# A change to a kernel

A Trainium2 kernel in Tile. Each change is traced through the code before it is run; then its result is given, and at the end why.

## The inputs

From the reference program:

~~~python
D_MODEL = 1024
BATCH = 1
SEQ = 1024
DEPTH = 1
CHUNK = 64
N_META = 16
META_PAD = CHUNK - N_META
A_HEADS = 6
A_DK = 64
A_DV = 64
A_WIDTH = A_HEADS * A_DV
B_HEADS = 6
B_HEADDIM = 64
B_WIDTH = B_HEADS * B_HEADDIM
B_GROUPS = 2
B_DSTATE = 128
B_CONV = 4
B_CONV_DIM = B_WIDTH + 2 * B_GROUPS * B_DSTATE
C_GROUPS = 16
C_GROUP_CH = 16
C_WIDTH = C_GROUPS * C_GROUP_CH
C_STATE = 64
D_MIX = A_WIDTH + B_WIDTH + C_WIDTH
D_FF = 4 * D_MODEL
SPLITS = (A_WIDTH, A_WIDTH, A_WIDTH, A_WIDTH, B_WIDTH, B_CONV_DIM, B_HEADS, C_WIDTH)
D_IN = sum(SPLITS)
ALPHA = (2 * DEPTH) ** 0.25
BETA = (8 * DEPTH) ** -0.25
LN_EPS = 1e-5
RMS_EPS = 1e-6
S5_MAX_RE = -1e-4
kernel_name = 'hybrid_hgrn2_ssd_s5_deepnorm'
_first_inputs = setup_inputs
_narrow_inputs = setup_inputs
~~~

The reference program's inputs, by name, type and shape:

~~~text
x: float32 [1, 1024, 1024]
meta_tokens: float32 [16, 1024]
w_in: float32 [1, 1024, 3078]
hgrn_lb_logits: float32 [1, 384]
hgrn_norm_w: float32 [1, 64]
m2_conv_w: float32 [1, 4, 896]
m2_conv_b: float32 [1, 896]
m2_dt_bias: float32 [1, 6]
m2_a_log: float32 [1, 6]
m2_d: float32 [1, 6]
m2_norm_w: float32 [1, 384]
s5_a_re: float32 [1, 16, 64]
s5_a_im: float32 [1, 16, 64]
s5_log_dt: float32 [1, 16]
s5_b_re: float32 [1, 16, 64, 16]
s5_b_im: float32 [1, 16, 64, 16]
s5_c_re: float32 [1, 16, 16, 64]
s5_c_im: float32 [1, 16, 16, 64]
s5_d: float32 [1, 256]
s5_glu_w: float32 [1, 256, 256]
s5_glu_b: float32 [1, 256]
w_out: float32 [1, 1024, 1024]
ln1_g: float32 [1, 1024]
ln1_b: float32 [1, 1024]
w_mlp_in: float32 [1, 1024, 4096]
w_mlp_out: float32 [1, 4096, 1024]
ln2_g: float32 [1, 1024]
ln2_b: float32 [1, 1024]
~~~

## The kernel

This version passes the check below. Parts that the changes do not touch are left out, as marked.

~~~python
from contextlib import ExitStack
import concourse.bass as bass
import concourse.tile as tile
from concourse import mybir
from concourse._compat import with_exitstack
F32 = mybir.dt.float32
F32R = mybir.dt.float32r
I32 = mybir.dt.int32
AF = mybir.ActivationFunctionType
ALU = mybir.AluOpType
AX = mybir.AxisListType
PSUM = bass.MemoryType.PSUM
DRAM = bass.MemoryType.DRAM
D = 1024
SEQ = 1024
META = 16
NPRE = 4
T = SEQ + META
KD = D // 128
DFF = 4096
ALPHA = 2.0 ** 0.25
LN_EPS = 1e-5
RMS_EPS = 1e-6
S5_MAX_RE = -1e-4
NCH = SEQ // 128
SL = 8
SJ = T // SL
MAGIC = 1.5 * 2.0 ** 23
TWO_PI = 6.283185307179586
GELU_C = 0.7978845608028654
_PACK = [("convw", 28), ("convb", 7), ("lbl", 3), ("hnw", 1), ("s5d", 2), ("glub", 2),
         ("are", 8), ("aim", 8), ("ldt", 8), ("bre", 128), ("bim", 128), ("cre", 128), ("cim", 128),
         ("dtb", 6), ("alog", 6), ("md", 6), ("mnw", 384)]
POFF = {}
# ... lines 35 to 38 left out
NPACK = _o
HALF = SEQ // 2
TB3 = [(0, 264), (264, 264), (META + HALF, HALF)]
TB2 = [(META, HALF), (META + HALF, HALF)]
def two_pi_parts():
    import math
    parts, rest = [], TWO_PI
    for _ in range(3):
        e = math.floor(math.log2(rest))
        q = 2.0 ** (e - 7)
        c = math.floor(rest / q) * q
        parts.append(c)
        rest -= c
    parts.append(rest)
    return parts
@with_exitstack
def tile_trunk(ctx, tc, xT, x_tok, w_vdt, w_ch, w_out, w_mi, w_mo, glu_w, pack, kconst,
               ln_gb, out, dbg=None):
    nc = tc.nc
    V, S, G, PE = nc.vector, nc.scalar, nc.gpsimd, nc.tensor
    dbg = dbg or {}
    def dump(name, ap):
        if name in dbg:
            nc.sync.dma_start(out=dbg[name], in_=ap)
    def tt(e, out, a, b, op):
        e.tensor_tensor(out=out, in0=a, in1=b, op=op)
    def mul(e, out, a, b):
        e.tensor_tensor(out=out, in0=a, in1=b, op=ALU.mult)
    def add(e, out, a, b):
        e.tensor_tensor(out=out, in0=a, in1=b, op=ALU.add)
    def sub(e, out, a, b):
        e.tensor_tensor(out=out, in0=a, in1=b, op=ALU.subtract)
    def stt(out, a, s, b, op0, op1):
        V.scalar_tensor_tensor(out=out, in0=a, scalar=s, in1=b, op0=op0, op1=op1)
    def ts(e, out, a, s1, s2=None, op0=ALU.mult, op1=None):
        if s2 is None:
            e.tensor_scalar(out=out, in0=a, scalar1=s1, scalar2=None, op0=op0)
        else:
            e.tensor_scalar(out=out, in0=a, scalar1=s1, scalar2=s2, op0=op0, op1=op1)
    def split(hi, lo, src, e=V):
        S.copy(hi, src)
        sub(e, lo, src, hi.bitcast(F32))
    def scale(out, src, col):
        S.activation(out=out, in_=src, func=AF.Identity, scale=col)
    def mm3(out, wh, wl, xh, xl, start, stop, **kw):
        PE.matmul(out, wh, xh, start=start, stop=False, **kw)
        PE.matmul(out, wh, xl, start=False, stop=False, **kw)
        PE.matmul(out, wl, xh, start=False, stop=stop, **kw)
    const = ctx.enter_context(tc.tile_pool(name="const", bufs=1))
    small = ctx.enter_context(tc.tile_pool(name="small", bufs=2))
    dram = ctx.enter_context(tc.tile_pool(name="dram", bufs=1, space=DRAM))
    sgp = ctx.enter_context(tc.tile_pool(name="sig", bufs=3, side="right"))
    cmx = ExitStack()
    cm = cmx.enter_context(tc.tile_pool(name="cm", bufs=1, side="right"))
    pk = cm.tile([128, NPACK], F32, name="pk")
    ident = const.tile([128, 128], F32, name="ident")
    kc = cm.tile([128, 706], F32, name="kc")
    def pc(name, *dims):
        o, w = POFF[name]
        a = pk[:, o:o + w]
        if dims:
            a = a.rearrange("p (a b) -> p a b", a=dims[0])
        return a
# ... lines 102 to 107 left out
    def rsqrt(out, x, n):
        i = small.tile([128, 8], F32, tag="rs_i", name="rs_i")
        h = small.tile([128, 8], F32, tag="rs_h", name="rs_h")
        t = small.tile([128, 8], F32, tag="rs_t", name="rs_t")
        i, h, t = i[:, :n], h[:, :n], t[:, :n]
        ts(V, i.bitcast(I32), x.bitcast(I32), 1, op0=ALU.logical_shift_right)
# ... lines 114 to 122 left out
    eps = const.tile([128, 2], F32, name="eps")
    V.memset(eps[:, 0:1], LN_EPS)
    V.memset(eps[:, 1:2], RMS_EPS)
    def rsqrt_log(out, x, n, scale, e):
        h = small.tile([128, 8], F32, tag="rs_h", name="rs_h")
        t = small.tile([128, 8], F32, tag="rs_t", name="rs_t")
        y = small.tile([128, 8], F32, tag="rs_i", name="rs_y")
# ... lines 130 to 139 left out
    slots = []
    rings = [lambda: wpool.tile([128, 512], F32, tag="raw", name="raw")]
    def load_raw(src):
        rings.append(rings.pop(0))
        raw = rings[-1]()
        nc.sync.dma_start(out=raw, in_=src)
        return raw
    def load_h(src, dst=None):
        return split_w(load_raw(src), dst)
    def split_w(raw, dst=None):
        if dst is None:
            slots.append(slots.pop(0))
            pool = slots[-1]
            hi = pool.tile([128, 512], F32R, tag="hi", name="hi")
            lo = pool.tile([128, 512], F32R, tag="lo", name="lo")
        else:
            hi, lo = dst
        split(hi, lo, raw)
        return hi, lo
    def load_w(src):
        return [load_h(src[:, 512 * j:512 * j + 512]) for j in range(2)]
    def kslices(w):
        return [[p.rearrange("p (k m) -> p k m", k=4)[:, k] for p in h] for h in w for k in range(4)]
    wpool = ctx.enter_context(tc.tile_pool(name="w", bufs=4))
    slots += [wpool] * 4
    def stage():
        return sgp.tile([128, 512], F32, tag="sig", name="sig")
# ... lines 167 to 169 left out
    for nm, n in (("x1", HALF), ("x0", H0)):
        xpool = xs_ctx.enter_context(tc.tile_pool(name=nm, bufs=1))
        xs.insert(0, [xpool.tile([128, KD, n], F32R, name=nm + p) for p in "hl"])
    def xcols(k, c0, n):
        half, o = (0, 0) if c0 < H0 else (1, H0)
        return [p[:, k, c0 - o:c0 - o + n] for p in xs[half]]
    hg = ExitStack()
    hpool = hg.enter_context(tc.tile_pool(name="hg", bufs=1, side="right", reuse_waits="tile"))
    NH = NCH // 2
    vt = [hpool.tile([128, 384], F32, name=f"v{t}") for t in range(NH + 1)]
    v_d = dram.tile([NH, 128, 384], F32, name="v_d")
    zf_d = dram.tile([128, 3, HALF], F32, name="zf_d")
    kf_d = dram.tile([128, 3, HALF], F32, name="kf_d")
    qr_d = dram.tile([128, 3, HALF], F32, name="qr_d")
    mb_small = cm.tile([128, 9, 6], F32, name="dtraw")
    G.memset(mb_small, 0.0)
    def tok(t):
        return (0, META) if t == 0 else (META + 128 * (t - 1), 128)
    stgx = ExitStack()
    stg = stgx.enter_context(tc.tile_pool(name="stg", bufs=1))
    s5 = ExitStack()
    spool = s5.enter_context(tc.tile_pool(name="s5", bufs=1))
    st0 = ExitStack()
    wv = st0.enter_context(tc.tile_pool(name="wv", bufs=1, side="right"))
    wvh = wv.tile([128, KD, 390], F32R, name="wvh")
    wvl = wv.tile([128, KD, 390], F32R, name="wvl")
    ps0 = st0.enter_context(tc.tile_pool(name="ps0", bufs=8, space=PSUM))
    pv = {t: ps0.tile([128, 512], F32, tag="pv", name="pv") for t in range(1, 9)}
    for k in range(KD):
        wr = wv.tile([128, 390], F32, tag="wvr", name="wvr", bufs=2)
        nc.sync.dma_start(out=wr, in_=w_vdt[:, k, :])
        xr = wv.tile([128, T], F32, tag="xr", name="xr", bufs=2)
# ... lines 202 to 222 left out
    p0 = ps0.tile([128, 512], F32, tag="pv", name="pv")
# ... lines 224 to 228 left out
    zq = hg.enter_context(tc.tile_pool(name="zq", bufs=1, side="right", reuse_waits="tile"))
    zf = zq.tile([128, 3, META + HALF], F32, name="zf")
    kf = zq.tile([128, 3, META + HALF], F32, name="kf")
    qr = zq.tile([128, 3, HALF], F32, name="qr")
    psM = ctx.enter_context(tc.tile_pool(name="psM", bufs=1, space=PSUM, reuse_waits="tile"))
    psG = ctx.enter_context(tc.tile_pool(name="psG", bufs=3, space=PSUM, reuse_waits="tile"))
    def pg():
        return psG.tile([128, 512], F32, tag="g", name="pg")
    def pm(tag, bufs):
        return psM.tile([128, 512], F32, tag=tag, name="pm_" + tag, bufs=bufs)
    def p_sc():
        return pm("sc", 2)
    def p_tr():
        return pm("tr", 1)
    def p_o():
        return pm("o", 2)
    def gemm_ch(j, blocks, evac):
        w = kslices(load_w(w_ch[j]))
        for c0, n in blocks:
            ps = pg()
            for k in range(KD):
                mm3(ps[:, :n], w[k][0], w[k][1], *xcols(k, c0, n), k == 0, k == KD - 1)
            evac(ps[:, :n], c0, n)
    u_d = dram.tile([2, 128, SL, SJ], F32, name="u_d")
    y_d = dram.tile([2, 128, SL, SJ], F32, name="y_d")
    mixA_d = dram.tile([128, 3, SEQ], F32, name="mixA_d")
    mixC_d = dram.tile([128, 2, SEQ], F32, name="mixC_d")
    def exp_small(out, x):
        k = spool.tile([128, 8], F32, name="ex_k", tag="ex_k")
        r = spool.tile([128, 8], F32, name="ex_r", tag="ex_r")
# ... lines 259 to 266 left out
        ts(V, out, out, 1.0, op0=ALU.add)
# ... lines 268 to 270 left out
    def s5_params():
        n8 = lambda nm: spool.tile([128, 8], F32, name=nm)
        are, aim, ldt = pc("are"), pc("aim"), pc("ldt")
# ... lines 274 to 277 left out
        ts(V, lre, are, S5_MAX_RE, op0=ALU.min)
# ... lines 279 to 296 left out
        ts(V, cs, cm1, 1.0, op0=ALU.add)
# ... lines 298 to 328 left out
    def bc(a, shape, axes):
        for ax in axes:
            a = a.unsqueeze(ax)
        return a.to_broadcast(shape)
    S5T = {}
    def s5_small():
        cs, sn, mag, lr, li, sre, sim = s5_params()
        tmp = [spool.tile([128, 128], F32, name=f"cts{i}") for i in range(2)]
        sh = [128, 8, 16]
        bbr = spool.tile(sh, F32, name="bbr")
        bbi = spool.tile(sh, F32, name="bbi")
        cmul(V, bbr, bbi, bc(sre, sh, [2]), bc(sim, sh, [2]), pc("bre", 8), pc("bim", 8), [8, 16], tmp)
        pwr = spool.tile([128, 8, 9], F32, name="pwr")
        pwi = spool.tile([128, 8, 9], F32, name="pwi")
# ... lines 343 to 351 left out
        e8 = [spool.tile([128, 8, 1], F32, name=f"e8{i}") for i in range(6)]
# ... lines 353 to 357 left out
        rho = spool.tile([128, 8], F32, name="rho")
# ... lines 359 to 361 left out
        ncr = spool.tile([128, 8, 16], F32, name="ncr")
        ts(V, ncr, pc("cre", 8), -1.0)
        S5T.update(bbr=bbr, bbi=bbi, pwr=pwr, pwi=pwi, e8=a, rho=rho, ncr=ncr)
    def s5_tables(ct):
        i4 = slice(4 * ct, 4 * ct + 4)
        tg = [spool.tile([128, 576], F32, tag=f"ctg{i}", name=f"ctg{i}") for i in range(2)]
        er = spool.tile([128, 4, SJ + 1], F32, tag="er", name="er")
        ei = spool.tile([128, 4, SJ + 1], F32, tag="ei", name="ei")
# ... lines 370 to 382 left out
        wt = spool.tile([128, 2, 4, 8, 16], F32, tag="bufA", name="wt")
# ... lines 384 to 386 left out
        cpr = spool.tile(sh5, F32, tag="cpr", name="cpr")
        cpn = spool.tile(sh5, F32, tag="cpn", name="cpn")
# ... lines 389 to 392 left out
    def s5_weights(ct, K):
        wt, cpr, cpn = K["wt"], K["cpr"], K["cpn"]
        W = spool.tile([128, 4, 2, 128], F32, tag="W5", name="W5")
# ... lines 396 to 402 left out
        Tz = spool.tile([128, 8, 128], F32, tag="Tz", name="Tz")
        for g2 in range(2):
            KS = spool.tile([16, 4, 240], F32, tag="bufC", name="KS")
# ... lines 406 to 418 left out
    def s5_in(ct):
        U = sp2.tile([128, 8, SJ], F32, tag="U5", name="U5")
        uv = u_d[ct].rearrange("(g c) s j -> s c g j", c=16)
        for s in range(8):
            nc.sync.dma_start(out=U[16 * s:16 * s + 16], in_=uv[7 - s])
        return U
    def s5_half(ct, K, U):
        W, er, ei = K["W"], K["er"], K["ei"]
        ta = spool.tile([128, 2, 4, SJ], F32, tag="bufA", name="ta5")
        tb = spool.tile([128, 2, 4, SJ], F32, tag="bufC", name="tb5")
# ... lines 429 to 446 left out
        X = ta
        V.memset(X[:, :, :, 0:1], 0.0)
        n = SJ - 1
        tg = [spool.tile([128, 576], F32, tag=f"ctg{i}", name=f"ctg{i}") for i in range(2)]
        cmul(V, X[:, 0, :, 1:SJ], X[:, 1, :, 1:SJ], z[:, 0, :, 0:n], z[:, 1, :, 0:n],
             er[:, :, 1:SJ], ei[:, :, 1:SJ], [4, n], tg)
        Y = spool.tile([128, 8, SJ], F32, tag="bufC", name="Y5")
# ... lines 454 to 466 left out
        y = sp2.tile([128, T], F32, name=f"g2{ct}")
        p = sp2.tile([128, T], F32, tag="uch", name="gp")
# ... lines 469 to 478 left out
    def s5_glu(g2):
        gw = sp2.tile([128, 2, 256], F32, name="gw")
        nc.sync.dma_start(out=gw, in_=glu_w)
        for co in range(2):
            mc = spool.tile([128, SEQ], F32, tag="bufC", name="mc")
            for tb in range(2):
# ... lines 485 to 490 left out
                sg = sp2.tile([128, 512], F32, tag="glus", name="glus")
# ... lines 492 to 496 left out
    def ev_to(dst):
        def f(ps, c0, n):
            S.copy(dst[:, c0:c0 + n], ps)
        return f
    lb = cm.tile([128, 3], F32, name="lb")
    oml = cm.tile([128, 3], F32, name="oml")
    def hg_bounds():
        lbl = pc("lbl")
        mx = cm.tile([128, 3], F32, name="lbmx")
        ex = cm.tile([128, 3], F32, name="lbex")
        rc = cm.tile([128, 3], F32, name="lbrc")
        V.tensor_copy(mx, lbl)
        sub(V, ex, lbl, mx)
        S.activation(out=ex, in_=ex, func=AF.Exp)
        V.reciprocal(rc, ex)
        mul(V, ex, ex, rc)
        sub(V, lb, ex, ex)
        ts(V, oml, lb, -1.0, 1.0, ALU.mult, ALU.add)
    def ev_f(ct):
        def f(ps, c0, n):
            near = c0 < META + HALF
            a = zf[:, ct, c0:c0 + n] if near else stage()
            k = kf[:, ct, c0:c0 + n] if near else stage()
            S.activation(out=a, in_=ps, func=AF.Sigmoid)
            S.activation(out=k, in_=ps, func=AF.Sigmoid, scale=-1.0)
            S.activation(out=a, in_=a, func=AF.Identity, scale=oml[:, ct:ct + 1], bias=lb[:, ct:ct + 1])
            if not near:
                nc.sync.dma_start(out=zf_d[:, ct], in_=a)
                nc.sync.dma_start(out=kf_d[:, ct], in_=k)
        return f
    def ev_q(ct):
        def f(ps, c0, n):
            sg = stage()
            S.activation(out=sg, in_=ps, func=AF.Sigmoid)
            if c0 < META + HALF:
                mul(V, qr[:, ct], sg, ps)
            else:
                mul(V, sg, sg, ps)
                nc.sync.dma_start(out=qr_d[:, ct], in_=sg)
        return f
    def ev_u(uch):
        def f(ps, c0, n):
            j0, nj = c0 // SL, n // SL
            S.copy(uch[:, :, j0:j0 + nj], ps.rearrange("p (j s) -> p s j", s=SL))
        return f
    xb_d = dram.tile([128, 7, T], F32, name="xb_d")
    convw, convb = pc("convw", 7), pc("convb")
    def proj_xbc(ct):
        raw = stg.tile([128, T + 3], F32, tag="craw", name="craw", bufs=2)
        V.memset(raw[:, 0:3], 0.0)
        gemm_ch(14 + ct, TB3, ev_to(raw[:, 3:T + 3]))
        cv = stg.tile([128, T], F32, tag="cv", name="cv", bufs=2)
        S.activation(out=cv, in_=raw[:, 0:T], func=AF.Identity, scale=convw[:, ct, 0:1], bias=convb[:, ct:ct + 1])
        for w in range(1, 4):
            stt(cv, raw[:, w:w + T], convw[:, ct, w:w + 1], cv, ALU.mult, ALU.add)
        sg = raw[:, 0:T]
        S.activation(out=sg, in_=cv, func=AF.Sigmoid)
        mul(V, cv, cv, sg)
        nc.sync.dma_start(out=xb_d[:, ct], in_=cv)
    sp2 = s5.enter_context(tc.tile_pool(name="s5b", bufs=1, reuse_waits="tile"))
    hg_bounds()
    def proj_u(ct):
        uch = sp2.tile([128, SL, SJ], F32, tag="uch", name="uch")
        gemm_ch(ct, TB3, ev_u(uch))
        nc.sync.dma_start(out=u_d[ct], in_=uch)
    proj_u(0)
    U = s5_in(0)
# ... lines 564 to 570 left out
    U = s5_in(1)
# ... lines 572 to 583 left out
    mb = mbx.enter_context(tc.tile_pool(name="mb", bufs=1, side="right", reuse_waits="tile"))
    St = cm.tile([128, 3, 64], F32, name="St")
    HB = []
    hwp = [None]
    def hg_buffers(n):
        wk = ExitStack()
        hw = wk.enter_context(tc.tile_pool(name=f"hw{n}", bufs=1, side="right", reuse_waits="tile"))
        hwp[0] = hw
        HB.clear()
        for i in range(n):
            hb = dict(A=hw.tile([128, 3, 2, 128], F32, name=f"A{i}"), B=hw.tile([128, 3, 128], F32, name=f"B{i}"),
                      QK=hw.tile([128, 3, 128], F32, name=f"QK{i}"), P=hw.tile([128, 6, 64], F32, name=f"P{i}"),
                      v0=hw.tile([128, 384], F32, name=f"v0_{i}"), Py=hw.tile([128, 6, 64], F32, name=f"Py{i}"),
                      F={h: hw.tile([128, 3, 128 // h], F32, name=f"F{h}_{i}") for h in (2, 4, 8, 16, 32, 64, 128)})
# ... lines 598 to 603 left out
    def hw_tile(shape, tag, bufs=1):
        return hwp[0].tile(shape, F32, tag=tag, name=tag, bufs=bufs)
    hms = slice(0, 64), slice(64, 128)
    km2 = cm.tile([128, 5, 32], I32, name="km2")
    for x in range(2):
        G.tensor_copy(km2[hms[x]], km.rearrange("p (a b) -> p a b", a=5)[hms[x], :, 32 * x:32 * x + 32])
    def hg_gates(hb, c0, n):
        hb["F"][1] = zf[:, :, c0:c0 + n]
        for ct in range(3):
            scale(hb["B"][:, ct, :n], kf[:, ct, c0:c0 + n], oml[:, ct:ct + 1])
    def hg_decay(hb, h, n, with_a):
        nb = n // (2 * h)
        F = hb["F"][h][:, :, :n // h].rearrange("p c (b two) -> p c b two", two=2)
        Bv = hb["B"][:, :, :n].rearrange("p c (b two l) -> p c b two l", two=2, l=h)
        if with_a:
            for hh in range(2):
                Av = hb["A"][hms[hh], :, hh, :n].rearrange("p c (b two l) -> p c b two l", two=2, l=h)[:, :, :, 1, :]
                mul(V, Av, Av, F[hms[hh], :, :, 0:1].to_broadcast([64, 3, nb, h]))
        mul(V, Bv[:, :, :, 0, :], Bv[:, :, :, 0, :], F[:, :, :, 1:2].to_broadcast([128, 3, nb, h]))
        mul(V, hb["F"][2 * h][:, :, :nb], F[:, :, :, 0], F[:, :, :, 1])
    def hg_keys(hb, n):
        ps = p_tr()
        for ct in range(3):
            PE.transpose(ps[0:n, ct * 128:ct * 128 + 128], hb["B"][:, ct, 0:n], ident)
        kd = hw_tile([128, 384], "kd")
        S.copy(kd[0:n], ps[0:n, 0:384])
        return kd
    def hg_state_mm(kd, v, n):
        ps = p_tr()
        for ct in range(3):
            for hh in range(2):
                h = 2 * ct + hh
                PE.matmul(ps[hms[hh], ct * 64:ct * 64 + 64], kd[0:n, h * 64:h * 64 + 64], v[0:n, h * 64:h * 64 + 64],
                          start=True, stop=True, skip_group_check=True)
        return ps[:, 0:192].rearrange("p (c v) -> p c v", c=3)
    def hg_meta():
        hb = HB[-1]
        hg_gates(hb, 0, META)
        for h in (1, 2, 4, 8):
            hg_decay(hb, h, META, False)
        kd = hg_keys(hb, META)
        ps = hg_state_mm(kd, vt[0], META)
        V.tensor_copy(St, ps)
    def hg_prep(c):
        hb = HB[c % len(HB)]
        c0 = 128 * (c % NH)
        hg_gates(hb, META + c0, 128)
        S.copy(hb["v0"][0:64], vt[1 + c % NH][0:64])
        q = qr[:, :, c0:c0 + 128]
        for hh in range(2):
            mul(V, hb["A"][hms[hh], :, hh, :], q[hms[hh]], hb["F"][1][hms[hh]])
        mul(V, hb["QK"], q, hb["B"])
# ... lines 656 to 679 left out
    def hg_out(c):
# ... lines 681 to 697 left out
        dg = small.tile([128, 6], F32, tag="dg", name="dg")
# ... lines 699 to 704 left out
    def hg_norm(c, o):
# ... lines 706 to 709 left out
        ms = small.tile([128, 6], F32, tag="ms", name="ms")
        rs = small.tile([128, 6], F32, tag="rs", name="rs")
        V.tensor_reduce(out=ms, in_=sq, axis=AX.X, op=ALU.add)
# ... lines 713 to 720 left out
        of = o.rearrange("p h v -> p (h v)")
# ... lines 722 to 726 left out
    sg_d = dram.tile([128, 3, SEQ], F32, name="sg_d")
    sz_d = dram.tile([128, 3, SEQ], F32, name="sz_d")
    hnw = pc("hnw")
    def ev_silu(dst, w):
        def f(ps, c0, n):
            sg = stage()
            S.activation(out=sg[:, :n], in_=ps, func=AF.Sigmoid)
            stt(sg[:, :n], sg[:, :n], w, ps, ALU.mult, ALU.mult)
            nc.sync.dma_start(out=dst[:, c0 - META:c0 - META + n], in_=sg[:, :n])
        return f
    outs = {}
    def hg_unit(c, j):
        if j == 0:
            hg_prep(c)
        elif j < 8:
            hg_level(c, 1 << (j - 1))
        elif j == 8:
            outs[c] = hg_out(c)
        else:
            hg_norm(c, outs.pop(c))
    def hg_units(cs, lag):
        us = []
        for st in range(lag * (len(cs) - 1) + 10):
            for i, c in enumerate(cs):
                if 0 <= st - lag * i < 10:
                    us.append(lambda c=c, j=st - lag * i: hg_unit(c, j))
        return us
    mixB_d = dram.tile([128, 3, SEQ], F32, name="mixB_d")
    f48 = lambda nm: cm.tile([128, 54], F32, name=nm)
    m54 = {}
    def mb_dt():
# ... lines 758 to 762 left out
        ts(V, q, e, 2.0, op0=ALU.add)
# ... lines 764 to 772 left out
        ae = cm.tile([128, 6], F32, name="ae")
# ... lines 774 to 788 left out
        dg = mb.tile([128, 3, 128], F32, name="diagD")
# ... lines 790 to 792 left out
    S2 = cm.tile([128, 6, 64], F32, name="S2")
    def col(nm, c):
        return m54[nm][:, 6 * c:6 * c + 6]
    def mb_keys(xb, c, n):
        p1, p2 = p_tr(), p_o()
# ... lines 798 to 801 left out
        bt = mb.tile([128, 256], F32, tag="bt", name="bt")
        S.copy(bt[0:n], p2[0:n, 0:256])
        xd = mb.tile([128, 6, 64], F32, tag="xd", name="xd")
        xe = mb.tile([128, 6, 64], F32, tag="xe", name="xe")
# ... lines 806 to 811 left out
    def mb_state_mm(bt, xe, n):
        ps = p_sc()
        for g in range(2):
            PE.matmul(ps[:, g * 192:g * 192 + 192], bt[0:n, g * 128:g * 128 + 128],
                      xe[0:n, 3 * g:3 * g + 3].rearrange("p h v -> p (h v)"),
                      start=(g == 0), stop=(g == 1), skip_group_check=True)
        return ps[:, 0:384].rearrange("p (h v) -> p h v", h=6)
    def mb_meta():
        xb = mb.tile([128, 7, 128], F32, tag="xb", name="xb", bufs=2)
        nc.sync.dma_start(out=xb[:, 0:5, 0:META], in_=xb_d[:, 0:5, 0:META])
        _, xe, bt = mb_keys(xb, 0, META)
        V.tensor_copy(S2, mb_state_mm(bt, xe, META))
    MS = {}
    def mb_load(c):
        c0 = META + 128 * c
        xb = mb.tile([128, 7, 128], F32, tag="xb", name="xb", bufs=2)
        nc.sync.dma_start(out=xb, in_=xb_d[:, :, c0:c0 + 128])
        MS[c] = dict(xb=xb)
    def mb_scores(c):
        m = MS[c]
        xb = m["xb"]
        L = mb.tile([128, 6, 128], F32, tag="L", name="L")
        for g in range(2):
            hs = slice(3 * g, 3 * g + 3)
            gd = mb.tile([128, 3, 128], F32, tag="gd", name="gd", bufs=2)
# ... lines 837 to 846 left out
        sc = mb.tile([128, 2, 128], F32, tag="scm", name="scm")
# ... lines 848 to 852 left out
    def mb_out(c):
# ... lines 854 to 856 left out
        py, pf = p_o(), p_tr()
        for j in range(3):
            PE.matmul(py[:, j * 128:j * 128 + 128], xb[:, j, :], m54["diag"][:, j, :], start=(j == 0), stop=False,
                      skip_group_check=True)
        for h in range(6):
            for x in hms:
                PE.matmul(py[x, h * 64:h * 64 + 64], L[:, h, x], xd[:, h, :], start=False, stop=(h == 5),
                          skip_group_check=True)
        for g in range(2):
# ... lines 866 to 869 left out
        y = mb.tile(sh6, F32, tag="y", name="y", bufs=3)
# ... lines 871 to 876 left out
    def mb_norm(c):
        m = MS[c]
        yf = m["y"].rearrange("p h v -> p (h v)")
        sz = mb.tile([128, 3, 128], F32, tag="sz", name="sz")
# ... lines 881 to 885 left out
        sq = mb.tile([128, 384], F32, tag="sqm", name="sqm")
        ms = small.tile([128, 2], F32, tag="msm", name="msm")
        rs = small.tile([128, 2], F32, tag="rsm", name="rsm")
# ... lines 889 to 896 left out
    def mb_final(c):
        yf = MS.pop(c)["y"].rearrange("p h v -> p (h v)")
        pt = p_tr()
        for j in range(3):
            PE.transpose(pt[:, j * 128:j * 128 + 128], yf[:, j * 128:j * 128 + 128], ident)
        cs = slice(128 * (c % NH), 128 * (c % NH) + 128)
        if c < NH:
            split(h1[0][0][2][:, 0:3, cs], h1[0][1][2][:, 0:3, cs], pt[:, 0:384].rearrange("p (c t) -> p c t", c=3))
        else:
            S.copy(yf, pt[:, 0:384])
            nc.sync.dma_start(out=mixB_d[:, :, 128 * c:128 * c + 128], in_=yf.rearrange("p (c t) -> p c t", c=3))
    def mamba(c):
        return [lambda: mb_load(c), lambda: mb_scores(c), lambda: mb_out(c), lambda: mb_norm(c), lambda: mb_final(c)]
    POS = [0, 1, 2, 4, 5, 6, 3, 7]
    def hk(half, j, k):
        p = h1[half][j]
        return p[k // 2][:, k % 2] if k < 4 else p[2][:, k - 4]
    def mix_in(half, k):
        src_d, o = ((mixA_d, 0), (mixB_d, 3), (mixC_d, 6))[k // 3]
        raw = load_raw(src_d[:, k - o, HALF * half:HALF * half + HALF])
        split(hk(half, 0, POS[k]), hk(half, 1, POS[k]), raw)
    def accumulate(t, dh, lhs, w, first, c0=0, nc_=512):
        cs = slice(512 * dh + c0, 512 * dh + c0 + nc_)
        ps = p_o()[:, 0:nc_]
        n = len(w)
        for j in range(n):
            mm3(ps, lhs[j][0], lhs[j][1], w[j][0][:, c0:c0 + nc_], w[j][1][:, c0:c0 + nc_], j == 0, j == n - 1)
        if first:
            stt(acc[t][:, cs], acc[t][:, cs], ALPHA, ps, ALU.mult, ALU.add)
        else:
            add(V, acc[t][:, cs], acc[t][:, cs], ps)
    def wout_units(half, ks, first, t_outer=False, load=True):
        us = []
        wd = {}
        def one(t, dh):
            if dh not in wd:
                wd[dh] = []
                for k in ks:
                    if load and dh == 0:
                        mix_in(half, k)
                    wd[dh].append(load_h(w_out[k][:, 512 * dh:512 * dh + 512]))
            if first and dh == 0:
                nc.sync.dma_start(out=acc[t], in_=x_tok[t * 128:(t + 1) * 128, :])
            tk = slice((t % NH) * 128, (t % NH) * 128 + 128)
            accumulate(t, dh, [(hk(half, 0, POS[k])[:, tk], hk(half, 1, POS[k])[:, tk]) for k in ks], wd[dh], first)
        ts_ = range(NH * half, NH * half + NH)
        order = [(t, dh) for t in ts_ for dh in range(2)] if t_outer else [(t, dh) for dh in range(2) for t in ts_]
        return [lambda t=t, dh=dh: one(t, dh) for t, dh in order]
    def part_stats(x, st, j, n=512):
        V.bn_stats(out=st[:, j], in_=x[:, n * j:n * j + n])
    def layer_norm(x, st=None, nv=768, vs=None):
        if st is None:
            st = small.tile([128, 2, 6], F32, tag="bst", name="bst")
            for j in range(2):
                part_stats(x, st, j)
        mv = small.tile([128, 2], F32, tag="mv", name="mv")
        V.bn_aggr(out=mv, in_=st.rearrange("p a b -> p (a b)"))
        rs = small.tile([128, 1], F32, tag="lrs", name="lrs")
        rsqrt_log(rs, mv[:, 1:2], 1, 1.0, 0)
        nm = small.tile([128, 1], F32, tag="lnm", name="lnm")
# ... lines 957 to 966 left out
    def load_gb(j0):
        for j in range(2):
            nc.sync.dma_start(out=gb[:, j], in_=ln_gb[j0 + j:j0 + j + 1, :].to_broadcast([128, D]))
    b_d = [dram.tile([128, KD, HALF], F32, name=f"b_d{h}") for h in range(2)]
    def h1_transpose(t):
        half, tt_ = t // 4, t % 4
        for q in range(2):
            ps = p_sc()
            for j in range(4):
                k = 4 * q + j
                PE.transpose(ps[:, j * 128:j * 128 + 128], acc[t][:, k * 128:k * 128 + 128], ident)
            pv4 = ps.rearrange("p (k t) -> p k t", k=4)
            cs = slice(tt_ * 128, tt_ * 128 + 128)
            for p, k0, n in (((0, 0, 2), (1, 2, 2)), ((2, 0, 4),))[q]:
                split(h1[half][0][p][:, :, cs], h1[half][1][p][:, :, cs], pv4[:, k0:k0 + n])
            sg = stage()
            S.copy(sg, ps)
            nc.sync.dma_start(out=b_d[half][:, 4 * q:4 * q + 4, cs], in_=sg.rearrange("p (k t) -> p k t", k=4))
    NF = 4
    NP = DFF // 128 // NF
    seen = set()
    def ff_tiles(half):
        ffp[half].append(ffp[half].pop(0))
        p = ffp[half][-1]
        return (p.tile([128, 512], F32R, tag="fh", name="fh"), p.tile([128, 512], F32R, tag="fl", name="fl"))
    def up(w, fhl, half, c0=0, n=512):
        ps = pg()[:, 0:n]
        cs = slice(c0, c0 + n)
        for k in range(KD):
            mm3(ps, w[k][0], w[k][1], hk(half, 0, k)[:, cs], hk(half, 1, k)[:, cs], k == 0, k == KD - 1)
        r = stage()[:, 0:n]
        relu2(r, ps)
        split(fhl[0][:, cs], fhl[1][:, cs], r)
    def relu2(r, ps):
        S.activation(out=r, in_=ps, func=AF.Relu)
        S.activation(out=r, in_=r, func=AF.Square)
    def down(fs, wd, t, dh, *part):
        tk = slice((t % NH) * 128, (t % NH) * 128 + 128)
        accumulate(t, dh, [(f[0][:, tk], f[1][:, tk]) for f in fs], wd, (t, dh) not in seen, *part)
        seen.add((t, dh))
    def up_units(p, halves, fs, blk=HALF):
        us = []
        ws = {}
        def one(j, half, c0, n):
            if j not in ws:
                ws[j] = kslices(load_w(w_mi[p * NF + j]))
            if c0 == 0:
                fs[half][j] = ff_tiles(half)
            up(ws[j], fs[half][j], half, c0, n)
        for j0 in range(0, NF, 2):
            for half in halves:
                for c0 in range(0, HALF, blk):
                    for j in (j0, j0 + 1):
                        us.append(lambda j=j, half=half, c0=c0: one(j, half, c0, blk))
        return us
    def down_units(p, halves, fs, last=(), ahead=False):
        us = []
        wd = {}
        def fetch(dh):
            wd[dh] = [load_h(w_mo[p * NF + j][:, 512 * dh:512 * dh + 512]) for j in range(NF)]
        if ahead:
            us.append(lambda: fetch(0))
        def one(t, dh):
            if dh not in wd:
                fetch(dh)
            down([fs[t // 4][j] for j in range(NF)], wd[dh], t, dh)
        ts_ = [t for h in halves for t in range(4 * h, 4 * h + 4)]
# ... lines 1034 to 1036 left out
        else:
            for dh in range(2):
                for t in ts_:
                    us.append(lambda t=t, dh=dh: one(t, dh))
                    if dh == 1 and t // 4 in last:
                        us.append(lambda t=t: finish(t))
        return us
    def piece(p, halves, last=(), blk=HALF, ahead=False):
        fs = {h: [None] * NF for h in halves}
        us, ds = up_units(p, halves, fs, blk), down_units(p, halves, fs, last, ahead)
        return us[:-1] + ds[:1] + us[-1:] + ds[1:] if ahead else us + ds
    T_d = {n: dram.tile([128, 2, 4, HALF], F32, name=f"T_d{n}") for n in (1, 3, 4)}
    strm = {}
    def stream(n):
        strm[n] = h1_tiles(h1p, "h1a", range(2))
        for i in range(2):
            for j in range(2):
                nc.sync.dma_start(out=strm[n][j][i].bitcast(F32), in_=T_d[n][:, j, 2 * i:2 * i + 2])
    def row_sums(t2h, t2l, pool):
        def away(n, k, x):
            o = [pool.tile([128, 512], F32R, tag=g, name=g) for g in ("fh", "fl")]
            split(*o, x)
            for j in range(2):
                S.dma_start(out=T_d[n][:, j, k], in_=o[j].bitcast(F32))
        def fetch(half, k):
            b = arp.tile([128, 512], F32, tag="ar", name="ar")
            nc.sync.dma_start(out=b, in_=b_d[half][:, k])
            return b
        t1, t2 = [], []
        def fetch11(k):
            b = arp.tile([128, 512], F32, tag="tw", name="b11", bufs=2)
            nc.sync.dma_start(out=b, in_=b_d[1][:, k])
            return b
        def first(k):
            t1.append(fetch(0, k))
            sub(V, t1[k], t1[k], fetch11(k))
            away(1, k, t1[k])
        def second(k):
            t2.append(fetch(0, k + 4))
            sub(V, t2[k], t2[k], t1[k])
            split(t2h[k], t2l[0][:, k], t2[k])
        def third(k):
            b = fetch11(k)
            sub(V, b, t2[k], b)
            away(3, k, b)
        def fourth(k):
            sub(V, t2[k], load_raw(b_d[1][:, k + 4]), t2[k])
            away(4, k, t2[k])
        def units(f):
            return [lambda k=k: f(k) for k in range(4)]
        return units(first), [lambda: stream(1)], units(second), units(third), units(fourth)
    def up_strassen(js, A, t2, again, ahead, beside):
        us = []
        W, S1, ps = {}, {}, {}
        ij = range(2)
        def raw(f, i, kh):
            return load_raw(w_mi[js[2 * f + i]][:, 512 * kh:512 * kh + 512])
        def rows(n):
            if n == "2":
                return [[t2[0][k], t2[1][:, k]] for k in range(4)]
            if n in "134":
                return [[strm[int(n)][j][k // 2][:, k % 2] for j in range(2)] for k in range(4)]
            half, k0 = {"11": (1, 0), "21": (1, 4), "22": (0, 4)}[n]
            return [[hk(half, j, k0 + k) for j in range(2)] for k in range(4)]
        def prod(i, w, n, start):
            b = rows(n)
            wk = [x.rearrange("p (k m) -> p k m", k=4) for x in W[w][i]]
            for k in range(4):
                mm3(ps[i], wk[0][:, k], wk[1][:, k], *b[k], start and k == 0, k == 3, skip_group_check=True)
        def tile_(f, half, i):
            A[js[2 * f + i], half] = a = arp.tile([128, 512], F32, tag="ar", name="ar")
            return a
        bank = {}
        def go(key, w, n, start, after):
            def f(i):
                if start:
                    bank[key, i] = {"a": pg, "b": (pg, p_tr)[i], "c": p_sc}[key]()
                ps[i] = bank[key, i]
                prod(i, w, n, start)
                after(i, ps[i])
            return [lambda i=i: f(i) for i in ij]
        def w5():
            W["s1"] = []
            for i in ij:
                S1[i] = arp.tile([128, 512], F32, tag="tw", name="tw", bufs=2)
                r, q = raw(1, i, 0), raw(1, i, 1)
                add(V, S1[i], r, q)
                W["s1"].append(split_w(S1[i]))
        def w1():
            W["11"], W["s2"], W["s3"] = [], [], []
            for i in ij:
                W["r11", i] = r = raw(0, i, 0)
                W["11"].append(split_w(r))
                sub(V, S1[i], S1[i], r)
        def w6():
            for i in ij:
                W["s2"].append(split_w(S1[i]))
        def w7():
            for i in ij:
                r = W["r11", i]
                sub(V, r, r, raw(1, i, 0))
                W["s3"].append(split_w(r))
        def w2():
            W["12"], W["s4"] = [], []
            for i in ij:
                W["r12", i] = r = raw(0, i, 1)
                W["12"].append(split_w(r))
        def w3():
            for i in ij:
                r = W["r12", i]
                sub(V, r, r, S1[i])
                W["s4"].append(split_w(r))
        def w4():
            W["22"] = [split_w(raw(1, i, 1)) for i in ij]
        def keep(f, half):
            return lambda i, p: S.copy(tile_(f, half, i), p)
        def total(f, half):
            def g(i, p):
                a = A[js[2 * f + i], half]
                add(V, a, a, p)
                relu2(a, a)
            return g
        us += [w5] + go("c", "s1", "1", True, keep(1, 0)) + [lambda: stream(3)] + beside[:2]
        us += [w1] + go("a", "11", "11", True, keep(0, 1)) + beside[2:]
        us += [w6] + go("a", "s2", "2", False, keep(0, 0))
        us += [w7] + go("a", "s3", "3", False, total(1, 0)) + [lambda: stream(4)]
        us += [w2] + go("b", "12", "21", True, total(0, 1))
        us += [w3] + go("c", "s4", "22", False, total(0, 0))
        us += ahead + [w4] + go("a", "22", "4", False, lambda i, p: relu2(tile_(1, 1, i), p))
        if again:
            us.append(lambda: stream(1))
        return us
    def strassen_units(fs, ts_, keep, b_op, sums=None, again=False, beside=()):
        us = []
# ... lines 1171 to 1174 left out
        def a_(i, f, tb):
            t0 = ts_[tb][0]
            c0 = 128 * (t0 % NH)
            return A[fs[f][i], t0 // NH][:, c0:c0 + n]
        def up_one(j, half):
            if j not in ws:
                ws[j] = kslices(load_w(w_mi[j]))
            ps = pg()
            w = ws[j]
            for k in range(KD):
                mm3(ps, w[k][0], w[k][1], hk(half, 0, k), hk(half, 1, k), k == 0, k == KD - 1)
            A[j, half] = arp.tile([128, 512], F32, tag="ar", name="ar")
            relu2(A[j, half], ps)
        def wide(make):
            res = []
            for i in ij:
                c0 = i * n % 512
                if c0 == 0:
                    tiles = make()
                res.append([x[:, c0:c0 + n] for x in tiles])
            return res
        def op_tiles():
            stq.append(stq.pop(0))
            return [stq[-1].tile([128, 512], F32R, tag=g, name=g) for g in ("fh", "fl")]
        def op(tiles):
            res = wide(op_tiles)
            for o, x in zip(res, tiles):
                split(*o, x)
            return res
        def rows(i, f, dh):
            return load_raw(w_mo[fs[f][i]][:, 512 * dh:512 * dh + 512])
        def w_op(name, raw):
            O[name] = [split_w(raw(i), d) for i, d in zip(ij, b_op(name))]
        def prod(name, ps, t, start=True):
            tk = slice(128 * t, 128 * t + 128)
            for i, a, b in zip(ij, O["a" + name], O["b" + name]):
                mm3(ps, a[0][:, tk], a[1][:, tk], b[0], b[1], start and i == 0, i == m - 1, skip_group_check=True)
        def into(t, dh, ps):
            cs = slice(512 * dh, 512 * dh + 512)
            if (t, dh) in seen:
                add(V, acc[t][:, cs], acc[t][:, cs], ps)
            else:
                stt(acc[t][:, cs], acc[t][:, cs], ALPHA, ps, ALU.mult, ALU.add)
            seen.add((t, dh))
        def r22(i):
            if keep:
                if i not in raws:
                    raws[i] = rows(i, 1, 1)
                return raws[i]
            return rows(i, 1, 1)
        def prep2():
            O["a2"] = op([a_(i, 1, 0) for i in ij])
        def ahead2():
            w_op("b2", lambda i: rows(i, 1, 0))
        def prep5():
            raws["U"] = U = [x[0] for x in wide(lambda: [stage()])]
            for i in ij:
                add(V, U[i], a_(i, 0, 1), a_(i, 1, 1))
            O["a5"] = op(U)
        def ahead5():
            def t1(i):
                T[i] = arp.tile([128, 512], F32, tag="tw", name="tw", bufs=m) if keep else tw[i]
                sub(V, T[i], rows(i, 0, 1), rows(i, 0, 0))
                return T[i]
            w_op("b5", t1)
        def prep3():
            U = raws["U"]
            for i in ij:
                sub(V, U[i], U[i], a_(i, 0, 0))
                sub(V, a_(i, 1, 0), a_(i, 1, 0), U[i])
            O["a3"] = op([a_(i, 1, 0) for i in ij])
            w_op("b3", r22)
        def prep1():
            O["a1"] = op([a_(i, 0, 0) for i in ij])
            if keep:
                ahead1()
        def ahead1():
            w_op("b1", lambda i: rows(i, 0, 0))
        def prep6():
            O["a6"] = op(raws["U"])
            def t2(i):
                sub(V, T[i], r22(i), T[i])
                return T[i]
            w_op("b6", t2)
        def prep7():
            for i in ij:
                sub(V, a_(i, 0, 1), a_(i, 0, 0), a_(i, 0, 1))
            O["a7"] = op([a_(i, 0, 1) for i in ij])
            def t3(i):
                r = rows(i, 0, 1)
                sub(V, r, r22(i), r)
                return r
            w_op("b7", t3)
        def prep4():
            O["a4"] = op([a_(i, 1, 1) for i in ij])
            def t4(i):
                sub(V, T[i], rows(i, 1, 0), T[i])
                return T[i]
            w_op("b4", t4)
        def one2(t):
            ps = pg()
            prod("2", ps, t)
            into(ts_[0][t], 0, ps)
        def one5(t):
            bank["c", t] = pg()
            prod("5", bank["c", t], t)
            into(ts_[1][t], 1, bank["c", t])
        def one3(t):
            prod("3", bank["c", t], t, False)
            into(ts_[0][t], 1, bank["c", t])
        def one1(t):
            bank[t] = p_sc() if t % 2 == 0 else p_o()
            prod("1", bank[t], t)
            into(ts_[0][t], 0, bank[t])
        def more(name, t, tb, dh):
            prod(name, bank[t], t, False)
            into(ts_[tb][t], dh, bank[t])
        js = fs[0] + fs[1]
        ahead = [ahead2, ahead5]
        if sums is not None:
            us += up_strassen(js, A, sums, again, ahead, list(beside))
        else:
            for j0 in range(0, len(js), 2):
# ... lines 1298 to 1302 left out
        if not keep:
            us += ones + [ahead5]
        us.append(prep2)
        us += [lambda t=t: one2(t) for t in nts]
        us += [prep5, lambda: one5(0), prep3]
        for t in nts[1:]:
            us += [lambda t=t: one5(t), lambda t=t: one3(t - 1)]
        us.append(lambda: one3(nt - 1))
        if keep:
            us += ones
        for prep, name, tb, dh in ((prep6, "6", 0, 1), (prep7, "7", 1, 1), (prep4, "4", 1, 0)):
            us.append(prep)
            us += [lambda t=t, name=name, tb=tb, dh=dh: more(name, t, tb, dh) for t in nts]
        return us
    def run(*streams):
        n = max(len(x) for x in streams)
        pos = [0] * len(streams)
        for i in range(1, n + 1):
            for j, x in enumerate(streams):
                while pos[j] < len(x) * i // n:
                    x[pos[j]]()
                    pos[j] += 1
    def finish(t):
        layer_norm(acc[t])
        nc.sync.dma_start(out=out[t * 128:(t + 1) * 128, :], in_=acc[t])
    def norm1(t):
        layer_norm(acc[t], None, D)
        dump(f"h1_{t}", acc[t])
# ... lines 1331 to 1338 left out
    mst = [mb_meta] + mamba(0)[:3] + mamba(1)[:3] + mamba(2)[:3]
    run(gt + xt[4:] + zt[0], [hg_meta] + hg_units(h0, 5), [lambda: None] * 24 + mst)
    wk.close()
    stgx.close()
# ... lines 1343 to 1346 left out
    ffp = [[ctx.enter_context(tc.tile_pool(name="ff", bufs=4, reuse_waits="tile"))], None]
    gbp = ctx.enter_context(tc.tile_pool(name="gb", bufs=1, reuse_waits="tile"))
    gb = gbp.tile([128, 2, D], F32, tag="gb", name="gb")
    w2 = [ctx.enter_context(tc.tile_pool(name="w2", bufs=2, reuse_waits="tile"))] * 2
    h1p = ctx.enter_context(tc.tile_pool(name="h1a", bufs=1, reuse_waits="tile"))
    def h1_tiles(pool, name, only=None):
        return [[pool.tile([128, (2, 2, 4)[i], 512], F32R, tag=f"{name}{j}{i}", name=f"{name}{j}{i}")
                 for i in (range(3) if only is None else only)] for j in range(2)]
    h1 = [h1_tiles(h1p, "h1a"), None]
    accp = ctx.enter_context(tc.tile_pool(name="acc", bufs=1, reuse_waits="tile"))
    acc = [accp.tile([128, D], F32, name=f"acc{t}") for t in h0]
    slots += [ctx.enter_context(tc.tile_pool(name="w3", bufs=2, reuse_waits="tile"))] * 2 + w2
    load_gb(0)
    run(mamba(0)[3:] + mamba(1)[3:] + mamba(2)[3:] + mamba(3), wout_units(0, (6, 7, 0, 1, 2), True))
    wk = hg_buffers(1)
    for t in range(NH):
# ... lines 1363 to 1367 left out
    mbb = sum([mamba(c) for c in h1_], [])
    wu = wout_units(0, (3, 4, 5), False, True, False)
    for f in wu + sum([[lambda t=t: norm1(t), lambda t=t: h1_transpose(t)] for t in h0], []):
        f()
    for f in mbb[:2] + hgb[:5]:
        f()
    pre = sum([piece(p, [0], (), 256 if p == 0 else HALF) for p in range(NPRE)], [])
    cut = len(pre) - 8
    cu2 = cut * 82 // 100
    run(pre[:cu2], hgb[5:], mbb[2:])
    for f in pre[cu2:cut]:
        f()
# ... lines 1380 to 1383 left out
    h1q = ctx.enter_context(tc.tile_pool(name="h1b", bufs=1, side="right", reuse_waits="tile"))
    h1[1] = h1_tiles(h1q, "h1b")
    acc += [h1q.tile([128, D], F32, name=f"acc{t}") for t in h1_]
    ffp[1] = [ctx.enter_context(tc.tile_pool(name="ff2", bufs=2, side="right", reuse_waits="tile"))] * 2
    stq = [ffp[0][0], ffp[0][0], ffp[1][0]]
    arx = ExitStack()
    arp = arx.enter_context(tc.tile_pool(name="ar", bufs=8, side="right", reuse_waits="tile"))
    t2h = [arp.tile([128, 512], F32R, tag="t2h", name="t2h", bufs=4) for k in range(4)]
    ff2 = ffp[1][0]
    t2l = []
    sums = row_sums(t2h, t2l, ff2)
    for f in wout_units(1, (6, 7, 0, 1, 2, 3, 4, 5), True):
        f()
    run(sum([[lambda t=t: norm1(t), lambda t=t: h1_transpose(t)] for t in h1_], []), pre[cut:])
    t2l.append(gbp.tile([128, 4, 512], F32R, tag="gb", name="t2l"))
    t2l = t2l[0]
    ffp[1] = [ffp[0][0]]
    p0 = piece(0, [1], (), HALF, True)
    for c in "u u f u w f u f f d d s n d n t d n t d n t d t d d".split():
        (p0 if c in "udw" else sums["fsn".index(c)] if c != "t" else sums[3]).pop(0)()
    for p in range(NPRE, NP):
        js = list(range(NF * p, NF * p + NF))
        for f in strassen_units((js[:2], js[2:]), (list(h0), list(h1_)), True, lambda name: [None] * 2, (t2h, t2l), p < NP - 1,
                                sums[4] if p == NPRE else ()):
            f()
    gb = gbp.tile([128, 2, D], F32, tag="gb", name="gb2")
    load_gb(2)
    rings_t2 = lambda: arp.tile([128, 512], F32, tag="t2h", name="raw", bufs=4)
    rings.append(rings_t2)
    tw = sum([[x[:, 0], x[:, 1]] for x in [h1p.tile([128, 2, 512], F32, tag=f"h1a0{i}", name="tw4") for i in range(2)]], [])
    b4 = [h1p.tile([128, 4, 512], F32R, tag=f"h1a{j}2", name="b4") for j in range(2)]
    us = strassen_units((list(range(NF, 2 * NF)), list(range(2 * NF, 3 * NF))), ([4, 5], [6, 7]), False,
                        lambda name: [[x[:, j] for x in b4] for j in range(4)] if name in ("b1", "b3", "b7") else [None] * 4)
    run(us, [lambda t=t: finish(t) for t in h0])
    rings[:] = [f for f in rings if f is not rings_t2]
    arx.close()
    ffp[1] = [ff2] * 2 + [ctx.enter_context(tc.tile_pool(name="ff3", bufs=2, side="right", reuse_waits="tile"))] * 2
    slots += [ctx.enter_context(tc.tile_pool(name="w4", bufs=2, side="right", reuse_waits="tile"))] * 2
    fs = {1: [None] * NF}
    for f in up_units(NPRE - 1, [1], fs):
        f()
    fs = fs[1]
    wr = h1_tiles(h1p, "h1a")
    wr = [[wr[j][i][:, k] for j in range(2)] for i in range(3) for k in range((2, 2, 4)[i])]
    wd = [[load_h(w_mo[(NPRE - 1) * NF + j][:, 512 * dh:512 * dh + 512], wr.pop(0)) for j in range(NF)] for dh in range(2)]
    stp = ctx.enter_context(tc.tile_pool(name="stat", bufs=1, side="right", reuse_waits="tile"))
    st = stp.tile([128, NH, 4, 6], F32, name="stat")
# ... lines 1431 to 1458 left out
    def rows(a):
        return np.broadcast_to(a.reshape(1, -1), (128, a.size))
    def st(a):
        return a.reshape(8, 128, -1).transpose(1, 0, 2).reshape(128, -1)
# ... lines 1463 to 1493 left out
def kernel(**inputs):
    import concourse.bacc as _bacc
    from concourse.bass_utils import run_bass_kernel_spmd as _run
    nc = _bacc.Bacc("TRN2", target_bir_lowering=False, num_devices=1)
    arrays = _layout(inputs)
    aps = {k: nc.dram_tensor(k, a.shape, mybir.dt.from_np(a.dtype), kind="ExternalInput").ap()
           for k, a in arrays.items()}
    out = nc.dram_tensor("out", (SEQ, D), F32, kind="ExternalOutput").ap()
    with tile.TileContext(nc) as tc:
        tile_trunk(tc, out=out, **aps)
    r = _run(nc, [arrays], core_ids=[0])
    return r.results[0]["out"].reshape(1, SEQ, D)
~~~

## The check

Each version is built for the chip and then run in the instruction-level simulator with its race detector on. The run must end, and the outputs must be finite and agree with the reference within bounds. A version can fail by a data race, a semaphore race, a deadlock, NaN or inf, wrong values, a read of memory that it has not written, or a refusal by the build. The simulator fills memory that was never written with NaN and refuses most reads of bytes that still belong to an earlier tile. Tile gives a tile its slot at its first write; tiles of one tag take their slots in the order in which the code first writes them, while other ready work may be reordered; a deadlock over slots is found when the kernel is built. The race detector takes semaphore waits and drains, with what follows from them, as order. Queue order serves between TensorE's matmuls and transposes, except in the row-tile case below; on another engine it does not order a compute instruction's write after an earlier compute instruction's read, whatever the distance. It also counts as data races, when nothing orders them, two engines on one PSUM bank and 32-partition quadrant, reads included; two matmuls from different row tiles of one tiling mode into one bank and quadrant; and two Pool instructions in which different Q7 cores both read or both write the same 16 partitions, the cores being counted from each operand's start partition. A wait on an engine's compute instruction covers its earlier compute instructions. Most reads of SBUF or PSUM bytes last written under another tensor's name are refused, padding included.

## Change 1, to the kernel above

~~~diff
--- before.py
+++ after.py
@@ -1159,8 +1159,9 @@
         us += [w5] + go("c", "s1", "1", True, keep(1, 0)) + [lambda: stream(3)] + beside[:2]
         us += [w1] + go("a", "11", "11", True, keep(0, 1)) + beside[2:]
         us += [w6] + go("a", "s2", "2", False, keep(0, 0))
-        us += [w7] + go("a", "s3", "3", False, total(1, 0)) + [lambda: stream(4)]
-        us += [w2] + go("b", "12", "21", True, total(0, 1))
+        p7 = [w7] + go("a", "s3", "3", False, total(1, 0)) + [lambda: stream(4)]
+        p2 = [w2] + go("b", "12", "21", True, total(0, 1))
+        us += p2 + p7 if beside else p7 + p2
         us += [w3] + go("c", "s4", "22", False, total(0, 0))
         us += ahead + [w4] + go("a", "22", "4", False, lambda i, p: relu2(tile_(1, 1, i), p))
         if again:
@@ -1399,7 +1400,7 @@
     t2l = t2l[0]
     ffp[1] = [ffp[0][0]]
     p0 = piece(0, [1], (), HALF, True)
-    for c in "u u f u w f u f f d d s n d n t d n t d n t d t d d".split():
+    for c in "u u f u w f u f f d n d n t d n t d n t d t s d d d".split():
         (p0 if c in "udw" else sums["fsn".index(c)] if c != "t" else sums[3]).pop(0)()
     for p in range(NPRE, NP):
         js = list(range(NF * p, NF * p + NF))
~~~

### Trace

1. The hunks.
 - Hunk 1, `up_strassen`: the units of `w7`, product "s3"·"3" and `stream(4)` become `p7`; `w2` and product "12"·"21" become `p2`. With `beside` non-empty (only p = NPRE = 4), `p2` precedes `p7`. It touches tag "raw", tags "hi"/"lo", banks "a" and "b", `A` tiles, `strm`.
 - Hunk 2, unit string: `s` (`stream(1)`) moves behind all `n` and `t`, and `d` units shift. It touches tags h1a00, h1a01, h1a10, h1a11, `T_d[1]`.

2. Hunk 2, counts. `piece(0,[1],(),HALF,True)` gives 3 up units, the fetch, 1 up, 8 down = 13. The new string has u 4, w 1, d 8, f 4, n 4, t 4, s 1. Each list is emptied, and `w` is still the fourth pop of `p0`.

3. Does a late `stream(1)` miss a reader or writer? It reads `T_d[1]`, written by `away(1, k, t1[k])` in the four `f` units, all earlier. Its first user is `go("c", "s1", "1", ...)`, after the loop. The tiles it displaces are half 0, k below 4; `p0` reads half 1 only, and `second`/`third` read `b_d`, `t1`, `t2`. This closes.

4. Hunk 1, PSUM. "a" holds two `pg` banks from product 11 through "s3" to product "22"·"4". "b" takes `pg` for i=0 and `p_tr` for i=1. Three `pg` banks suffice: a0, a1, b0. "c" keeps two `p_sc` banks. The starts are unchanged: "12" starts its own bank, and "s3" continues "a" with start False. No other group opens in those banks between.

5. Hunk 1, values. `total(0, 1)` needs `A[...,1]` from `keep(0, 1)`, already made. `total(1, 0)` needs `keep(1, 0)`, made at the start. `w3` reads r12 and S1; S1 last changed in `w1`. Product "3" still precedes `stream(4)`. The arithmetic is the same.

6. Hunk 1, raw tiles. `rings` begins with one maker, `wpool.tile(... tag="raw")`, with pool `bufs=4`. The printed append of `rings_t2` comes after this loop. Lifetimes at p = 4:
 - `w1`: `W["r11", i] = r = raw(0, i, 0)`, two tiles, last used in `w7`.
 - `beside`: `load_raw(b_d[1][:, k + 4])`, freed after each sub.
 - `w2`, now next: `W["r12", i] = r = raw(0, i, 1)`, two tiles, last used in `w3`.
 Live after `w2`: r11_0, r11_1, r12_0, r12_1 = 4 of 4.
 - `w7`, i=0: `sub(V, r, r, raw(1, i, 0))` needs a fifth. The old order held only the r11 pair there.

7. Which of the four can be freed first? r11_0 is read by that very sub and then by its split. r11_1 waits on its own sub with a still later raw tile. r12_i is freed by `w3`: `sub(V, r, r, S1[i])` and `split_w(r)`. The sub has its inputs and could be scheduled ahead. Can the split also go ahead, letting the build escape?

8. `split_w` rotates `slots`: wpool ×4, w3 ×2, w2 ×2 after the printed extension. Splits without dst since then: 10 (wout 6,7,0,1,2), 6 (3,4,5), 4·16 = 64 for `pre`, 16 for wout half 1, 16 for `p0`; the sum is 112 = 14·8. So the ring stands at its first wpool entry. At p = 4:
 - `w5`: wpool, wpool
 - `w1`: wpool, wpool
 - `w6`: w3, w3
 - `w2`: w2, w2
 - `w7`: wpool, wpool
 - `w3`: wpool, wpool
 The s3 and s4 pairs share wpool's tags "hi" and "lo".

9. First writes of one tag keep code order, so s4's `S.copy(hi, src)` cannot precede s3's. The s3 copy reads r11_0 after the sub with the fifth raw tile. That tile waits for a raw slot; an r12 slot waits for s4's split, which waits for s3's. The cycle is closed: raw(1,0,0) → r12 release → s4 "hi" → s3 "hi" → raw(1,0,0).

10. Could hidden lines break it? Lines 1343 to 1346, 1363 to 1367, 1380 to 1383 and 1171 to 1174 are left out; a second ring maker or extra splits there would alter steps 6 and 8. None is printed, so nothing is assumed.

11. Other slots. "ar" with 8 bufs: t2[0..3] end in `beside`, before the new order starts, and `p2` allocates none. "tw" with 2 holds S1 as before.

12. Weighing: hunk 2 closes, and PSUM and values close. The fifth "raw" tile over four slots is met on every schedule and while slots are allotted, before any simulated run. The forecast is a slot deadlock found at build.

Verdict before the run: it deadlocks (chance of passing: 7 in 100).

### Result

The version deadlocked.

~~~text
DeadlockException: Deadlock detected!
Tile gb2_11184 (needed by I-11185, InstDMACopy from kernel.py::969) is waiting for a slot of tag 'gb' of pool 'gb' (bufs=1); all of that tag's slots are held by t2l_7943.
Tile raw_11197 (needed by I-11198, InstDMACopy from kernel.py::145) is waiting for a slot of tag 't2h' of pool 'ar' (bufs=4); all of that tag's slots are held by t2h_7279, t2h_7280, t2h_7281, t2h_7282.
Tile raw_8606 (needed by I-8607, InstDMACopy from kernel.py::145) is waiting for a slot of tag 'raw' (without tag= or offset=, a tile's tag is its name) of pool 'w' (bufs=4); all of that tag's slots are held by raw_8464, raw_8471, raw_8562, raw_8568.
Tile h1a00_8650 (needed by I-8654, InstDMACopy from kernel.py::1054) is waiting for a slot of tag 'h1a00' (without tag= or offset=, a tile's tag is its name) of pool 'h1a' (bufs=1); all of that tag's slots are held by h1a00_8438.
Tile h1a10_8652 (needed by I-8655, InstDMACopy from kernel.py::1054) is waiting for a slot of tag 'h1a10' (without tag= or offset=, a tile's tag is its name) of pool 'h1a' (bufs=1); all of that tag's slots are held by h1a10_8440.
Tile h1a01_8651 (needed by I-8656, InstDMACopy from kernel.py::1054) is waiting for a slot of tag 'h1a01' (without tag= or offset=, a tile's tag is its name) of pool 'h1a' (bufs=1); all of that tag's slots are held by h1a01_8439.
Tile h1a11_8653 (needed by I-8657, InstDMACopy from kernel.py::1054) is waiting for a slot of tag 'h1a11' (without tag= or offset=, a tile's tag is its name) of pool 'h1a' (bufs=1); all of that tag's slots are held by h1a11_8441.
If the tiles on a line above must be live at the same time, raise bufs= for their tag or give some of them another tag.
  line 1503, in kernel: with tile.TileContext(nc) as tc:
~~~

## Trying a fix

Steps 6 to 9 found it: raw_8606 is the fifth raw tile, requested by w7, while raw_8464, raw_8471, raw_8562 and raw_8568 are the r11 and r12 pairs filling bufs=4. The repair must consume r11 before r12 loads; only the products need swapping, and no space is added.

~~~diff
--- before.py
+++ after.py
@@ -1160,7 +1160,7 @@
         us += [w1] + go("a", "11", "11", True, keep(0, 1)) + beside[2:]
         us += [w6] + go("a", "s2", "2", False, keep(0, 0))
-        p7 = [w7] + go("a", "s3", "3", False, total(1, 0)) + [lambda: stream(4)]
+        p7 = go("a", "s3", "3", False, total(1, 0)) + [lambda: stream(4)]
         p2 = [w2] + go("b", "12", "21", True, total(0, 1))
-        us += p2 + p7 if beside else p7 + p2
+        us += [w7] + (p2 + p7 if beside else p7 + p2)
         us += [w3] + go("c", "s4", "22", False, total(0, 0))
         us += ahead + [w4] + go("a", "22", "4", False, lambda i, p: relu2(tile_(1, 1, i), p))
~~~

With w7 ahead of w2 in both orders, the raw loads and splits keep the passing kernel's order, so at most four raw tiles must be live. The s3 operands stay live across product 12, but their hi/lo slots are next needed by ahead5, after product s3. PSUM needs banks a0, a1 and b0 of three. The remaining risk is the later stream(1) or a left-out line; both look small. Chance of passing: 90 in 100.

The patched version passed the check.

The patched version passed: both hunks now build and run together, though no run tested the move of `stream(1)` alone, and the patched version was not run on a chip. The patch cures the fault; it gives up only deferring `w7` behind `w2`, while product "12" still precedes "s3". The try's "must consume r11 before r12 loads" is too strong: a fifth raw slot would also break the cycle, if space allows.

## Why change 1 failed

A tile that waits for a slot needs a holder that can end without it. Here the cycle rests on the printed `bufs=4` and on Tile keeping the first writes of one tag in code order. Before the change, `w7` stood ahead of `w2`, so the first pair of staging tiles could end before the second pair took slots.

On a chip. The build stops while the instructions are being ordered, so no program exists and nothing reaches a chip.

The trace in hindsight. The forecast of a slot deadlock at build was right. Steps 6, 7 and 9 decided it.

The split count in step 8 rests on the left-out lines that step 10 names, so the exact pool of the s3 and s4 splits is not shown by the message. The first result settles step 10's doubt in one respect: no left-out line gave the build an escape. Step 3's move of `stream(1)` did not reach the simulator in that run; it did in the patched version, which passed with it.

To carry over. When units that keep staging tiles for a later unit are reordered, count the tiles of that tag live at each new allocation against `bufs`, and follow whether any holder can be released without passing through the waiting unit, including first-write order of shared tags.
